# A change to a kernel

A Trainium2 kernel in raw Bass. Each change is traced through the code before it is run; then its result is given, and at the end why.

## The inputs

From the reference program:

~~~python
D_MODEL = 1024
BATCH = 1
SEQ = 512
DEPTH = 2
D_MIX = D_MODEL
D_LRU = D_MIX // 2
H_LRU = 8
LRU_BLK = D_LRU // H_LRU
CONV_W = 4
LRU_C = 8.0
D_NSA = D_MIX - D_LRU
HEAD_DIM = 64
N_HEADS = D_NSA // HEAD_DIM
N_KV = 2
GROUP = N_HEADS // N_KV
KV_W = N_KV * HEAD_DIM
CMP_LEN = 32
CMP_STRIDE = 16
CMP_HID = 256
SLC_BLK = 64
SLC_TOPK = 16
WINDOW = 512
WIN_QBLK = 128
SLC_QBLK = 64
ROPE_THETA = 10000.0
EPS = 1e-6
NEG = -1e30
FORCE_BONUS = 1e4
SCALE = HEAD_DIM ** -0.5
D_IN = 2 * D_LRU + 2 * D_NSA + 6 * KV_W + 3 * N_HEADS
kernel_name = 'hymba_griffin_nsa_hybrid'
F32 = jnp.float32
_drawn_inputs = setup_inputs
def setup_inputs(seed: int = 0) -> dict:
    key = jax.random.key(seed)
    ks = jax.random.split(key, 20)
    nrm = lambda k, shape, scale: jax.random.normal(k, shape, dtype=F32) * scale
    u = jax.random.uniform(ks[7], (DEPTH, D_LRU), dtype=F32, minval=0.9, maxval=0.999)
    a0 = u ** (1.0 / LRU_C)
    return {
        'x': nrm(ks[0], (BATCH, SEQ, D_MODEL), 1.0),
        'norm_g': 1.0 + nrm(ks[1], (DEPTH, D_MODEL), 0.02),
        'w_in': nrm(ks[2], (DEPTH, D_MODEL, D_IN), D_MODEL ** -0.5),
        'conv_w': nrm(ks[3], (DEPTH, CONV_W, D_LRU), CONV_W ** -0.5),
        'conv_b': nrm(ks[4], (DEPTH, D_LRU), 0.02),
        'lru_wa': nrm(ks[5], (DEPTH, H_LRU, LRU_BLK, LRU_BLK), LRU_BLK ** -0.5),
        'lru_ba': nrm(ks[6], (DEPTH, D_LRU), 0.02),
        'lru_wi': nrm(ks[8], (DEPTH, H_LRU, LRU_BLK, LRU_BLK), LRU_BLK ** -0.5),
        'lru_bi': nrm(ks[9], (DEPTH, D_LRU), 0.02),
        'lru_lambda': jnp.log(a0) - jnp.log1p(-a0),
        'cmp_pos_k': nrm(ks[10], (DEPTH, CMP_LEN, HEAD_DIM), 0.1),
        'cmp_pos_v': nrm(ks[11], (DEPTH, CMP_LEN, HEAD_DIM), 0.1),
        'cmp_k_w1': nrm(ks[12], (DEPTH, CMP_LEN * HEAD_DIM, CMP_HID), (CMP_LEN * HEAD_DIM) ** -0.5),
        'cmp_k_w2': nrm(ks[13], (DEPTH, CMP_HID, HEAD_DIM), CMP_HID ** -0.5),
        'cmp_v_w1': nrm(ks[14], (DEPTH, CMP_LEN * HEAD_DIM, CMP_HID), (CMP_LEN * HEAD_DIM) ** -0.5),
        'cmp_v_w2': nrm(ks[15], (DEPTH, CMP_HID, HEAD_DIM), CMP_HID ** -0.5),
        'w_out': nrm(ks[16], (DEPTH, D_MIX, D_MODEL), D_MIX ** -0.5),
        'final_g': 1.0 + nrm(ks[17], (D_MODEL,), 0.02),
    }
def setup_inputs(seed=0):
    import zlib
    import numpy as np
    out = dict(_drawn_inputs(seed))
    spreads = {}
    factors = {'norm_g': 4.944,
     'lru_ba': 8.0,
     'lru_bi': 8.0,
     'cmp_pos_k': 8.0,
     'cmp_pos_v': 3.366,
     'final_g': 2.875}
    for name, (base, spread) in spreads.items():
        noise = np.random.default_rng([zlib.crc32(name.encode()), seed]).standard_normal(out[name].shape)
        drawn = base * np.exp(spread * noise) if base else spread * noise
        out[name] = __import__('jax').numpy.asarray(drawn.astype(out[name].dtype))
    for name, factor in factors.items():
        out[name] = (out[name] * factor).astype(out[name].dtype)
    return out
~~~

## The kernel

This version passes the check below. Parts that the changes do not touch are left out, as marked.

~~~python
from contextlib import ExitStack
import numpy as np
import concourse.bass as bass
from concourse import mybir
F32, F32R, BF16 = mybir.dt.float32, mybir.dt.float32r, mybir.dt.bfloat16
ALU, ACT, AX = mybir.AluOpType, mybir.ActivationFunctionType, mybir.AxisListType
P = 128
D_MODEL, SEQ, DEPTH = 1024, 512, 2
D_LRU = D_NSA = 512
LRU_BLK, CONV_W = 64, 4
HD, N_KV, GROUP = 64, 2, 4
CMP_LEN, CMP_STRIDE, CMP_HID = 32, 16, 256
EPS, BIG = 1e-6, 1e30
KT = D_MODEL // P
TT = SEQ // P
CT = D_LRU // P
NC = SEQ // CMP_STRIDE - CMP_LEN // CMP_STRIDE + 1
NPAIR = CMP_LEN // 2
NBLK = N_KV * NC
NCOL = NBLK + 2
HT = CMP_HID // P
COL_U, COL_GL, COL_Q, COL_GN = 0, 512, 1024, 1536
COL_KC, COL_VC, COL_KS, COL_VS, COL_KW, COL_VW, COL_GATE = 2048, 2176, 2304, 2432, 2560, 2688, 2816
N_GATE, GATE_COLS = 24, 32
PG, PFG, PCW, PCB, PBA, PBI, PLAM, NPAR = 0, 16, 24, 56, 64, 72, 80, 88
N_STAGE, N_RING, N_PT, N_E, N_SWP = 4, 3, 3, 6, 2
N_PAIR_COL = 2 * P
FIRST_PIECES = (5, 6)
ROUND_PIECES = ((3,) * 9 + (2,) + (1,) * 5 + (2,) * 8 + (1,), (4,) * 9 + (3,) + (2,) * 5 + (3,) * 8 + (1,))
X_AHEAD = 3
FIRST, SECOND, LAST = "kc", "vc", "vw"
GROUPS = [(0, 0), (0, 2), (0, 1), (1, 0), (1, 1), (1, 2), (2, 0), (2, 2), (2, 1), (3, 2), (3, 0), (3, 1)]
def group_order(i):
    return [group for group in GROUPS if group[0] == i]
def group_end(key):
    if key[0] == "C":
        return (key[1], 2) if key[2] == 1 else None
    return key[1:3] if key[3:] == (1, key[1]) else None
def probs_before(i, b, pair):
    if i == 0 or (i, b) == (1, 0):
        return []
    if i == 1:
        return [(0, 0, pair), (0, 1, pair)]
    return [(1, 0, pair), (1, 1, pair)] if (i, b) == (2, 0) else [(i, 0, pair)] if b else [(i - 1, 1, pair)]
def score_steps():
    steps = []
    for i in range(TT):
        for b in range(2):
            heads = [(pair, r) for pair in range(2) for r in range(2)]
            n = (4, 2, 1, 1)[i]
            steps += [(i, b, tuple(heads[at:at + n])) for at in range(0, 4, n)]
    return steps
def exp_parts(step, n):
    many = len(step[2])
    if many == 1:
        return [(0, n)]
    return [(at, g) for at in range(n * many // 2, (n + 1) * many // 2) for g in range(N_KV)]
def attention(l):
    rounds = []
    for i, b in GROUPS:
        tiles = [("P", i, b, pair, k) for pair in range(2) for k in range(i + 1)] if b < 2 else [("C", i, pair) for pair in range(2)]
        rounds += [tiles[at:at + 2] for at in range(0, len(tiles), 2)]
    pieces = [("F", ("Z", l, f"gn{r}"), p) for r in range(4) for p in range(KT)]
    pieces += [("F", ("OL", l, j), p) for j in range(KT // 2) for p in range(KT)]
    if l == DEPTH - 1:
        pieces += [("G", l, t, c, p) for t in range(TT - 1) for c in range(2) for p in range(CT)]
    taken = 0
    def fill(n):
# ... lines 69 to 83 left out
        def put(st):
            nonlocal silus
            out.append(st)
            if st[0] == "SG":
                silus += 1
        def finish(n, i):
            due.setdefault(n, []).append(("Y", l, i))
            due.setdefault(n + 2, []).append(("YH", l, "n", i))
            due.setdefault(n + 5, []).append(("YL", l, "n", i))
# ... lines 93 to 127 left out
    turned = {key[1:4]: n for n, tiles in enumerate(rounds) for key in tiles if key[0] == "P"}
    def score(n):
        if not ahead:
            return []
        i, b, heads = ahead[0]
        if any(turned[unit] > n for pair, _ in heads for unit in probs_before(i, b, pair)):
            return []
        return [ahead.pop(0)]
    def exps(step):
        return [("EX", l, step, n) for n in range(2)]
# ... lines 138 to 160 left out
def schedule():
    s = []
    for l in range(DEPTH):
        def z(name, early=()):
            if early:
                s.extend([("ZP", l, name, 0, KT // 2), *((st[0], l, *st[1:]) for st in early), ("ZP", l, name, KT // 2, KT)])
            else:
                s.append(("ZP", l, name, 0, KT))
            s.extend([("Z", l, name), ("HI", l)])
        def c1(kv, *parts):
            s.extend(("C1", l, kv, part) for part in parts)
        def add(*steps):
            s.extend((st[0], l, *st[1:]) for st in steps)
        if l == 0:
            add(*(("XT", m) for m in range(X_AHEAD)))
            for k in range(KT + 4):
                if k + X_AHEAD < KT:
                    add(("XT", k + X_AHEAD))
                if k < KT:
                    add(("ZP", "kc", k, k + 1))
# ... lines 181 to 244 left out
def stem(name):
    return name.rstrip("0123")
def ends_chunk(st):
    return st[0] in ("Z", "ON") or (st[0] == "F" and st[2] == KT - 1)
def chunk_of(st):
    return st[1] if st[0] == "F" else st
# ... lines 251 to 333 left out
    def pieces(key):
        if key[0] in ("ON", "OT"):
            return 2
        return 2 if key[0] == "Z" and stem(key[2]) in ("q", "gn") else 1
    @staticmethod
    def z_keys(key):
        return [key] if key[0] == "Z" else [(key[0], key[1], 2 * key[2] + mm) for mm in range(2)]
    @staticmethod
    def use(uses, key, who, banks):
        def last(bank):
            return max((n for n, u in enumerate(uses) if u[2] == bank), default=-1)
        bank = min(range(banks), key=last)
        uses.append((key, who, bank, last(bank)))
    def freed(self, uses, n):
        who = uses[n][1]
        return who, sum(u[1] == who for u in uses[:n + 1])
def hybrid_trunk(nc, x, norm_g, w_in, conv_w, conv_b, lru_wa, lru_ba, lru_wi, lru_bi, lru_lambda,
# ... lines 351 to 357 left out
    with ctx:
        def sb(name, shape, dt=F32):
            return ctx.enter_context(nc.sbuf_tensor(name, shape, dt))
        def sem(name):
            return ctx.enter_context(nc.semaphore(name))
        def psum(name, n):
            return [ctx.enter_context(nc.psum_tensor(f"{name}{k}", [P, SEQ], F32)) for k in range(n)]
        xT = sb("xT", [P, KT, SEQ])
        h_hi, h_lo = sb("h_hi", [P, KT, SEQ], F32R), sb("h_lo", [P, KT, SEQ], F32R)
        y_hi, y_lo = sb("y_hi", [P, CT, SEQ], F32R), sb("y_lo", [P, CT, SEQ], F32R)
        stage = sb("stage", [P, N_STAGE, KT * P])
        w_hi, w_lo = sb("w_hi", [P, N_RING, KT * P], F32R), sb("w_lo", [P, N_RING, KT * P], F32R)
        probs = sb("probs", [P, 8, SEQ])
        probsT = sb("probsT", [P, N_PT + 1, SEQ])
        q_st = sb("q_st", [P, 8, SEQ], F32R)
        k_st = sb("k_st", [P, 2, 2, SEQ], F32R)
        v_sb = sb("v_sb", [P, 2, TT, P])
        silu_g = sb("silu_g", [P, 4, SEQ])
        cosT, sinT = sb("cosT", [P, SEQ]), sb("sinT", [P, SEQ])
        ident, ones = sb("ident", [P, P]), sb("ones", [P, P])
        ident_b, causal_b = sb("ident_b", [P, 2, P], BF16), sb("causal_b", [P, 2, P], BF16)
        E = sb("E", [P, N_E, SEQ])
        swp = sb("swp", [P, N_SWP, SEQ])
        rstd, pick = sb("rstd", [P, SEQ]), sb("pick", [P, N_GATE])
        gate_w = sb("gate_w", [P, KT, GATE_COLS])
        upad = sb("upad", [P, SEQ + CONV_W - 1])
        cmpb = sb("cmpb", [P, NPAIR * NCOL])
        w_gates = sb("w_gates", [P, CT, 2 * LRU_BLK])
        w2 = sb("w2", [P, 2, HT, HD])
        par, posT = sb("par", [P, NPAR]), sb("posT", [P, 2, DEPTH, NPAIR])
        hb, hid = sb("hb", [P, HT, NCOL]), sb("hid", [P, HT, NBLK])
        halves, fold = sb("halves", [P, CMP_HID]), sb("fold", [P, NCOL])
        kc_bd, vc_sb = sb("kc_bd", [P, N_KV * NC]), sb("vc_sb", [NC, N_KV, HD])
        mask_c, row_ok = sb("mask_c", [P, TT, NC]), sb("row_ok", [P, TT])
        gates = sb("gates", [P, TT, N_GATE])
        mn, rs, coef = sb("mn", [P, 2, N_KV, 4]), sb("rs", [P, 2, 8]), sb("coef", [P, 8])
        mnc, rsc = sb("mnc", [P, TT, 8]), sb("rsc", [P, TT, 8])
        soft = sb("soft", [P, 5, 8])
        nsp, psp = sb("nsp", [P, 8]), sb("psp", [P, 8])
        hba, hbi = sb("hba", [P, 8]), sb("hbi", [P, 8])
        ms, mhalf, rt = sb("ms", [P, TT]), sb("mhalf", [P, TT]), sb("rt", [P, TT])
        x_sq = sb("x_sq", [P, TT])
        par_row, pos_row = E[:, 0, 0:P], E[:, 0, P:2 * P]
        flat = cmpb[:, :].rearrange("p (j c) -> p j c", c=NCOL)
        sc = cmpb[:, 0:TT * 8 * NC].rearrange("p (i h c) -> p i h c", i=TT, c=NC)
        fin_sq, fin_ms, fin_rt = sb("fin_sq", [P, TT, 2]), sb("fin_ms", [P, TT]), sb("fin_rt", [P, TT])
        x_tok = probs[:, :, :].rearrange("p (t a) n -> p t (a n)", t=TT)
        dump = [E[:, 2:4, :], E[:, 4:6, :], silu_g[:, 0:2, :], silu_g[:, 2:4, :]]
        sq_tmp, sq_acc, spread_c = swp[:, 0, :], upad[:, CONV_W - 1:], upad[:, CONV_W - 1:]
        diag = probs[:, 0, :]
        UC, A = [probs[:, 0, :], probs[:, 1, :]], [probs[:, 2, :], probs[:, 3, :]]
        M, IU = [probs[:, 4, :], probs[:, 5, :]], [probs[:, 6, :], probs[:, 7, :]]
        THR, THI, TH, SQ = (probsT[:, n, :] for n in range(4))
        wide_c = probsT[:, N_PT, :]
        yn_hi, yn_lo = q_st[:, 0:GROUP, :], q_st[:, GROUP:2 * GROUP, :]
        z_ps, s_ps, t_ps = psum("z_ps", 2), psum("s_ps", 2), psum("t_ps", 2)
        (o_ps,), (a_ps,) = psum("o_ps", 1), psum("a_ps", 1)
        x_banks = [*t_ps, s_ps[0]]
        o_banks, z_banks, aux_banks = [o_ps, a_ps], [*z_ps, o_ps], [a_ps, s_ps[1]]
        x_in = [sem(f"x_in{c}") for c in range(TT)]
        norm_in, par_in, tab_in, small_in = sem("norm_in"), sem("par_in"), sem("tab_in"), sem("small_in")
        x_turned, x_copied, x_squared, x_mean = sem("x_turned"), sem("x_copied"), sem("x_squared"), sem("x_mean")
        staged = [sem(f"staged{k}") for k in range(N_STAGE)]
        stored = sem("stored")
        hi_split, lo_dve, cmp_used = sem("hi_split"), sem("lo_dve"), sem("cmp_used")
        z_full, z_dve = sem("z_full"), sem("z_dve")
        gates_full, gates_read = sem("gates_full"), sem("gates_read")
        a_full, a_dve, a_act = sem("a_full"), sem("a_dve"), sem("a_act")
        s_full, t_full = sem("s_full"), sem("t_full")
        dve_link, pool_link = sem("dve_link"), sem("pool_link")
        first_consts = sem("first_consts")
        consts, lam_ok, exp_lam, lru_par = sem("consts"), sem("lam_ok"), sem("exp_lam"), sem("lru_par")
        x_new, h_hi_ok, h_lo_ok = sem("x_new"), sem("h_hi_ok"), sem("h_lo_ok")
        squared, sq_added, root_ok, diag_ok = sem("squared"), sem("sq_added"), sem("root_ok"), sem("diag_ok")
        gate_tanh, silu_ok = sem("gate_tanh"), sem("silu_ok")
        conv_ok, a_ok, th_ok, sq_ok, m_ok, root_m = sem("conv_ok"), sem("a_ok"), sem("th_ok"), sem("sq_ok"), sem("m_ok"), sem("root_m")
        ylru_ok, ylru_hi, ylru_lo = sem("ylru_ok"), sem("ylru_hi"), sem("ylru_lo")
        flat_ok, flat_act, hid_in, hid_tanh, hid_ok = sem("flat_ok"), sem("flat_act"), sem("hid_in"), sem("hid_tanh"), sem("hid_ok")
        rot_ok, rope_hi, rope_lo, swapped = sem("rot_ok"), sem("rope_hi"), sem("rope_lo"), [sem(f"swapped{k}") for k in range(N_SWP)]
        cs_sub, cs_exp, cs_ok = sem("cs_sub"), sem("cs_exp"), sem("cs_ok")
# ... lines 438 to 444 left out
        N_CONST = 7
        def wait_z(eng, key):
            before = plan.z[z_no[key]][3]
            if before >= 0:
                who, count = plan.freed(plan.z, before)
                eng.wait_ge(z_free[who], count)
        def wait_aux(eng, key):
            before = plan.aux[aux_no[key]][3]
            if before >= 0:
                who, count = plan.freed(plan.aux, before)
                eng.wait_ge(a_free[who], count)
        def z_bank(key):
            return z_banks[plan.z[z_no[key]][2]]
        def aux_bank(key):
            return aux_banks[plan.aux[aux_no[key]][2]]
        def e_slot(key):
            return E[:, e_no[key] % N_E, :]
        def stage_of(key):
            return stage[:, load_no[key] % N_STAGE, :]
        def gate_part(key):
            return stage_of(key)[:, 0:KT * GATE_COLS].rearrange("p (k n) -> p k n", k=KT)
        def hi_count(n):
            return sum(key[2] != "gate" for key in plan.split[:n + 1])
        def split_into(n):
            key, slot = plan.split[n], n % N_RING
            if key[0] == "OT":
                return [h[:, 2 * key[2]:2 * key[2] + 2, :].rearrange("p a n -> p (a n)") for h in (h_hi, h_lo)]
            return [w_hi[:, slot, :], w_lo[:, slot, :]]
        def fin_half(t, c):
            return xT[:, c * CT:(c + 1) * CT, t * P:(t + 1) * P]
        def per_layer(things, l):
            return len(things) // DEPTH * l
        def wait_low(eng, n):
            eng.wait_ge(lo_dve, n + 1)
        def prob_cols(i, b):
            return b * P if i == 0 else (1 - b) * 2 * P if i == 1 else 0
        def wait_turned(eng, key):
            d = data_no[key]
            eng.wait_ge(pt_dve if d % 2 else pt_act, d // 2 + 1)
        def wait_turn_bank(eng, n):
            if n >= 2:
                old = plan.turns[n - 2]
                if old[1] == "B":
                    eng.wait_ge(spread_ok, plan.coef_no[(old[0], old[2], old[3])] + 1)
                else:
                    wait_turned(eng, old)
        def o_bank(l, i, b):
            return o_banks[group_no[(l, i, b)] % 2]
        def flat_in(eng, l, kv, g):
# ... lines 494 to 500 left out
            for h in range(2):
                for a in range(2):
                    dst = flat[h * HD:(h + 1) * HD, a * 8:a * 8 + 8, g * NC:(g + 1) * NC]
                    if g == 0:
                        ins = eng.activation(dst, tokens[:, h, :, a:a + NC], ACT.Copy)
                    else:
                        ins = eng.tensor_copy(dst, tokens[:, h, :, a:a + NC])
            return ins
        def x_part(eng, c):
            cols = slice(c * 2 * P, (c + 1) * 2 * P)
            eng.dma_start(x_tok[:, :, cols], x[0].rearrange("(t p) n -> p t n", p=P)[:, :, cols]).then_inc(x_in[c], 16)
        def chunk_done(n):
            return z_no[plan.z_keys(plan.split[n])[-1]] + 1
# ... lines 514 to 619 left out
        def _(pool):
            links = [0]
            def link(ins):
                links[0] += 1
                ins.then_inc(pool_link, 1)
                pool.wait_ge(pool_link, links[0])
            link(pool.memset(ident[:, :], 0.0))
            link(pool.affine_select(out=ident[:, :], in_=ident[:, :], compare_op=ALU.not_equal, fill=1.0,
                                    base=0, pattern=[[-1, P]], channel_multiplier=1))
            pool.memset(ones[:, :], 1.0).then_inc(first_consts, 1)
            link(pool.memset(ident_b[:, :, :], 0.0))
            for h in range(2):
                rows = slice(h * HD, (h + 1) * HD)
                link(pool.affine_select(out=ident_b[rows, :, :], in_=ident_b[rows, :, :], compare_op=ALU.not_equal, fill=1.0, base=0,
                                        pattern=[[HD, 2], [-1, P]], channel_multiplier=1))
            gate_rows = ident[:, :].rearrange("p (j n) -> p j n", n=GATE_COLS)[:, :, GATE_COLS - N_GATE:GATE_COLS]
            link(pool.tensor_tensor(pick[:, :], gate_rows[:, 0, :], gate_rows[:, 1, :], ALU.add))
            link(pool.tensor_tensor(pick[:, :], pick[:, :], gate_rows[:, 2, :], ALU.add))
            pool.tensor_tensor(pick[:, :], pick[:, :], gate_rows[:, 3, :], ALU.add).then_inc(consts, 1)
            pool.tensor_tensor(fold[:, :], ident[:, 0:NCOL], ident[:, NCOL:2 * NCOL], ALU.add).then_inc(consts, 1)
            link(pool.memset(causal_b[:, :, :], 0.0))
            for h in range(2):
# ... lines 642 to 655 left out
            def add_square(tag, m):
                n = tag * KT + m
                pool.wait_ge(squared, n + 1)
                if m == 0:
                    pool.tensor_copy(sq_acc, sq_tmp).then_inc(sq_added, 1)
                else:
                    pool.wait_ge(sq_added, n)
                    pool.tensor_tensor(sq_acc, sq_acc, sq_tmp, ALU.add).then_inc(sq_added, 1)
            def root(tag):
                if tag < 0:
                    pool.wait_ge(x_mean, 1)
                else:
                    pool.wait_ge(a_dve, plan.freed(plan.aux, aux_no[("ss", tag)])[1])
                pool.tensor_tensor(rt[:, :], ms[:, :], mhalf[:, :], ALU.pow).then_inc(root_ok, 1)
# ... lines 670 to 682 left out
                        pool.wait_ge(rot_ok, n - N_SWP + 1)
                    if name == "ks" and l >= 1:
                        pool.wait_ge(sq_added, KT * l)
                    for a in range(4):
                        pool.dma_start(swp[32 * a:32 * a + 32, n % N_SWP, :],
                                       e_slot((l, name))[32 * (a ^ 1):32 * (a ^ 1) + 32, :]).then_inc(swapped[n % N_SWP], 16)
                elif kind == "FMEAN":
                    t = st[2]
                    pool.wait_ge(fin_mean, t + 1)
                    pool.tensor_tensor(fin_rt[:, t:t + 1], fin_ms[:, t:t + 1], mhalf[:, 0:1], ALU.pow).then_inc(fin_root, 1)
        @block.scalar
        def _(act):
            def split_hi(n):
                key = plan.split[n]
                if key[2] == "gate":
                    return
                act.wait_ge(staged[load_no[key] % N_STAGE], plan.staged_at[key])
                if key[0] == "OT":
                    act.wait_ge(z_full, z_no[("Z", key[1], f"gn{GROUP - 1}")] + 1)
                elif n >= N_RING:
                    act.wait_ge(z_full, chunk_done(n - N_RING))
                act.activation(split_into(n)[0], stage_of(key), ACT.Copy).then_inc(hi_split, 1)
            def norm_tile(tag, m):
                n = tag * KT + m
                if tag + 1 < DEPTH:
                    col = PG + KT + n
                    act.activation(h_hi[:, m, :], xT[:, m, :], ACT.Copy, scale=par[:, col:col + 1]).then_inc(h_hi_ok, 1)
                if n >= 1:
                    act.wait_ge(sq_added, n)
                act.activation(sq_tmp, xT[:, m, :], ACT.Square).then_inc(squared, 1)
            def rstd_in(tag):
                act.wait_ge(a_full, aux_no[("rb", tag)] + 1)
                act.activation(rstd[:, :], aux_bank(("rb", tag))[:, :], ACT.Copy).then_inc(a_act, 1)
            def evicted(l, name):
                act.wait_ge(z_dve, plan.freed(plan.z, z_no[("Z", l, name)])[1])
            act.dma_start(par_row[PG:PG + DEPTH * KT, :], norm_g.rearrange("l (m p) -> (l m) p", p=P)).then_inc(norm_in, 16)
            x_part(act, 1)
            x_part(act, 3)
            act.wait_ge(a_dve, 1)
            for m in range(KT):
                act.wait_ge(x_copied, m + 1)
                act.activation(h_hi[:, m, :], xT[:, m, :], ACT.Copy, scale=par[:, PG + m:PG + m + 1]).then_inc(h_hi_ok, 1)
                if m in (1, 5):
                    split_hi(m // 4)
                if m == 6:
                    for c in range(TT):
                        act.wait_ge(x_in[c], 16)
                if m >= 6:
                    for t in (2 * m - 12, 2 * m - 11):
                        act.activation(dump[t].rearrange("p a n -> p (a n)"), x_tok[:, t, :], ACT.Square,
                                       accum_out=x_sq[:, t:t + 1]).then_inc(x_squared, 1)
            split_hi(2)
            split = N_RING
            for st in sched:
                kind = st[0]
                if kind == "ON":
                    act.wait_ge(x_new, KT * st[1] + 2 * st[2] + 1)
                    norm_tile(st[1], 2 * st[2])
                if kind in ("ON", "HI") and split < len(plan.split):
                    split_hi(split)
                    split += 1
                if kind == "RB":
                    rstd_in(st[1] - 1)
                if kind == "SOFT0":
                    act.wait_ge(lam_ok, 1)
                    act.activation(soft[:, 2, :], soft[:, 1, :], ACT.Exp, scale=-1.0).then_inc(exp_lam, 1)
                if kind == "TANH":
                    _, l, name = st
                    evicted(l, name)
                    act.activation(silu_g[:, int(name[-1]), :], e_slot((l, name)), ACT.Tanh, scale=0.5).then_inc(gate_tanh, 1)
                elif kind == "GATES":
                    _, l, t = st
                    n = CT * l + t
                    if n >= 1:
                        act.wait_ge(m_ok, n)
                    for h in range(2):
                        act.wait_ge(gates_full, 2 * n + h + 1)
                        for ab, (dst, bias) in enumerate(((THR, hba), (THI, hbi))):
                            of = slice((ab ^ h) * LRU_BLK, ((ab ^ h) + 1) * LRU_BLK)
                            act.activation(dst[h * LRU_BLK:(h + 1) * LRU_BLK, :], t_ps[h][of, :], ACT.Tanh, bias=bias[of, n:n + 1],
                                           scale=0.5).then_inc(gates_read, 1)
                    act.wait_ge(gates_read, 4 * n + 4)
                    if n == 0:
                        act.wait_ge(lru_par, 1)
                    act.activation(A[t % 2], THR, ACT.Exp, bias=nsp[:, n:n + 1], scale=nsp[:, n:n + 1]).then_inc(a_ok, 1)
                    act.activation(TH, THR, ACT.Tanh, bias=psp[:, n:n + 1], scale=psp[:, n:n + 1]).then_inc(th_ok, 1)
                    act.wait_ge(a_ok, n + 1)
                    act.activation(SQ, A[t % 2], ACT.Square).then_inc(sq_ok, 1)
                elif kind == "SQRT":
                    _, l, half = st
                    act.wait_ge(m_ok, CT * l + 2 * half + 2)
                    for t in (2 * half, 2 * half + 1):
                        act.activation(M[t % 2], M[t % 2], ACT.Sqrt, scale=0.25).then_inc(root_m, 1)
                elif kind == "YH" and st[2] == "n":
                    _, l, _, i = st
                    act.wait_ge(ynsa_ok, TT * l + i + 1)
                    act.activation(yn_hi[:, :, i * P:(i + 1) * P],
                                   e_slot((l, f"y{i}")).rearrange("p (r q) -> p r q", r=GROUP),
                                   ACT.Copy).then_inc(ynsa_hi, 1)
                elif kind == "YH":
                    _, l, t = st
                    act.wait_ge(ylru_ok, CT * l + t + 1)
                    if l >= 1 and t == 0:
                        act.wait_ge(z_full, z_no[("OL", l - 1, KT - 1)] + 1)
                    act.activation(y_hi[:, t, :], UC[t % 2], ACT.Copy).then_inc(ylru_hi, 1)
                elif kind == "FLAT":
                    _, l, kv = st
                    flat_in(act, l, kv, 0).then_inc(flat_act, 1)
                elif kind == "C1E":
                    key = ("C1", *st[1:])
                    act.wait_ge(a_full, aux_no[key] + 1)
                    act.activation(halves[:, :], aux_bank(key)[:, 0:CMP_HID], ACT.Copy).then_inc(a_act, 1)
                elif kind == "SILUT":
                    c = 2 * st[1] + st[2]
                    act.wait_ge(hid_in, c + 1)
                    act.activation(hid[:, :, :], hb[:, :, 0:NBLK], ACT.Tanh, scale=0.5).then_inc(hid_tanh, 1)
                elif kind == "RHI":
                    _, l, name = st
# ... lines 801 to 805 left out
                    else:
                        hi = k_st[:, 0 if name == "ks" else 1, 0, :]
                    ins = act.activation(hi, e_slot(st[1:]), ACT.Copy)
                    ins.then_inc(rope_hi, 1)
                elif kind == "TURNE":
# ... lines 811 to 814 left out
                    if name == "gate":
                        act.activation(gates[:, :, :], a_ps[:, 0:TT * N_GATE].rearrange("p (t n) -> p t n", t=TT),
                                       ACT.Tanh, scale=0.5).then_inc(a_act, 1)
                    else:
                        act.activation(v_sb[:, 0 if name == "vs" else 1, :, :],
                                       a_ps[:, :].rearrange("p (t n) -> p t n", t=TT), ACT.Copy).then_inc(a_act, 1)
                elif kind == "CS1":
                    act.wait_ge(cs_sub, st[1] + 1)
                    act.activation(sc[:, :, :, :], sc[:, :, :, :], ACT.Exp, scale=-1.0).then_inc(cs_exp, 1)
                elif kind == "EX":
                    _, l, step, half = st
# ... lines 826 to 835 left out
                    for at, g in exp_parts(step, half):
                        pair, r = heads[at]
                        col = 2 * (2 * pair + r) + g
                        act.wait_ge(min_ok, N_KV * m + g + 1)
                        act.activation(probs[:, 4 * pair + 2 * g + r, c0:c0 + W], s_ps[g][:, at * W:(at + 1) * W], ACT.Exp, scale=-1.0,
                                       bias=mn[:, m % 2, g, at:at + 1], accum_out=rs[:, b, col:col + 1]).then_inc(exp_ok, 1)
                elif kind == "T":
                    key = (st[1], *st[2])
                    if key[1] != "B" and data_no[key] % 2 == 0:
                        n, d, rows = turn_no[key], data_no[key], P if key[1] == "P" else NC
                        act.wait_ge(t_full, n + 1)
                        if d >= N_PT:
                            act.wait_ge(pv_done, d - N_PT + 1)
                        act.activation(probsT[0:rows, d % N_PT, :], t_ps[n % 2][0:rows, :], ACT.Copy).then_inc(pt_act, 1)
                    elif key[1] == "B":
                        l, _, i, b = key
# ... lines 852 to 856 left out
                        else:
                            act.wait_ge(o_done, group_no[(l, i - 1, 1)] + 1)
                        act.activation(spread_c, t_ps[turn_no[key] % 2][:, :], ACT.Copy).then_inc(spread_ok, 1)
                elif kind == "ON":
                    act.wait_ge(x_new, KT * st[1] + 2 * st[2] + 2)
                    norm_tile(st[1], 2 * st[2] + 1)
                elif kind == "GE":
                    _, l, t, c = st
                    act.wait_ge(z_full, z_no[("G", l, t, c)] + 1)
                    act.activation(swp[:, c, :], z_bank(("G", l, t, c))[:, :], ACT.Square, scale=D_MODEL ** -0.5,
                                   accum_out=fin_sq[:, t, c:c + 1]).then_inc(fin_squared, 1)
                elif kind == "FSCALE":
                    t = st[2]
                    act.wait_ge(fin_root, t + 1)
                    act.wait_ge(fin_read, 2 * t + 1)
                    act.activation(fin_half(t, 0), fin_half(t, 0), ACT.Copy, scale=fin_rt[:, t:t + 1]).then_inc(fin_act, 1)
        @block.vector
        def _(dve):
            links = [0]
            def link(ins):
                links[0] += 1
                ins.then_inc(dve_link, 1)
                dve.wait_ge(dve_link, links[0])
            def h_low(tag, m):
                n = (tag + 1) * KT + m
                dve.wait_ge(h_hi_ok, n + 1)
                dve.scalar_tensor_tensor(out=h_lo[:, m, :], in0=xT[:, m, :], scalar=par[:, PG + n:PG + n + 1],
                                         in1=h_hi[:, m, :].bitcast(F32), op0=ALU.mult, op1=ALU.subtract).then_inc(h_lo_ok, 1)
            def split_lo(n):
                key = plan.split[n]
                if key[2] == "gate":
                    dve.wait_ge(staged[load_no[key] % N_STAGE], plan.staged_at[key])
                    if key[1] >= 1:
                        dve.wait_ge(z_full, z_no[("Z", key[1] - 1, "gate")] + 1)
                    scale = par[:, PG + KT * key[1]:PG + KT * (key[1] + 1)].rearrange("p (k a) -> p k a", a=1)
                    dve.tensor_tensor(gate_w[:, :, :], gate_part(key), scale.to_broadcast([P, KT, GATE_COLS]),
                                      ALU.mult).then_inc(lo_dve, 1)
                    return
                dve.wait_ge(hi_split, hi_count(n))
                hi, lo = split_into(n)
                dve.tensor_tensor(lo, stage_of(plan.split[n]), hi.bitcast(F32), ALU.subtract).then_inc(lo_dve, 1)
            def mean_square(tag):
                dve.wait_ge(a_full, aux_no[("ss", tag)] + 1)
                dve.tensor_scalar(ms[:, :], aux_bank(("ss", tag))[:, 0:TT], 1.0 / D_MODEL, EPS, ALU.mult, ALU.add).then_inc(a_dve, 1)
            def diagonal(tag):
                dve.wait_ge(root_ok, tag + 2)
                for t in range(TT):
                    ins = dve.tensor_scalar(diag[:, t * P:(t + 1) * P], ident[:, :], rt[:, t:t + 1], None, ALU.mult)
                ins.then_inc(diag_ok, 1)
            def wait_e(key):
# ... lines 907 to 921 left out
            def projected(st):
# ... lines 923 to 931 left out
                    dst = e_slot((l, name))
                if name == FIRST:
                    dve.wait_ge(a_act, plan.freed(plan.aux, aux_no[("rb", l - 1)])[1])
                if stem(name) == "q":
                    dve.scalar_tensor_tensor(out=dst, in0=z_bank(st)[:, :], scalar=-(HD ** -0.5), in1=rstd[:, :],
                                             op0=ALU.mult, op1=ALU.mult).then_inc(z_dve, 1)
                else:
                    dve.tensor_tensor(dst, z_bank(st)[:, :], rstd[:, :], ALU.mult).then_inc(z_dve, 1)
                dve.wait_ge(z_dve, plan.freed(plan.z, z_no[st])[1])
            lam, LG, RC, S2 = par[:, PLAM:PLAM + 8], soft[:, 0, :], soft[:, 3, :], soft[:, 4, :]
            def lambda_in():
                dve.wait_ge(a_dve, 3)
                dve.tensor_scalar(hba[:, :], par[:, PBA:PBA + 8], 0.5, None, ALU.mult)
                dve.tensor_scalar(hbi[:, :], par[:, PBI:PBI + 8], 0.5, None, ALU.mult)
                link(dve.tensor_scalar(LG, lam, -1.0, None, ALU.mult))
                dve.tensor_tensor(soft[:, 1, :], lam, LG, ALU.max).then_inc(lam_ok, 1)
            def softplus():
                dve.wait_ge(exp_lam, 1)
                link(dve.tensor_scalar(RC, soft[:, 2, :], 2.0, None, ALU.add))
                link(dve.reciprocal(RC, RC))
                link(dve.tensor_tensor(RC, RC, soft[:, 2, :], ALU.mult))
                link(dve.tensor_tensor(S2, RC, RC, ALU.mult))
                link(dve.tensor_scalar(soft[:, 2, :], S2, 1.0 / 19, None, ALU.mult))
                for n in (17, 15, 13, 11, 9, 7, 5, 3):
                    link(dve.scalar_tensor_tensor(out=soft[:, 2, :], in0=soft[:, 2, :], scalar=1.0 / n, in1=S2,
                                                  op0=ALU.add, op1=ALU.mult))
                link(dve.scalar_tensor_tensor(out=RC, in0=soft[:, 2, :], scalar=1.0, in1=RC, op0=ALU.add, op1=ALU.mult))
                link(dve.tensor_scalar(LG, LG, 0.0, None, ALU.max))
                link(dve.scalar_tensor_tensor(out=LG, in0=RC, scalar=2.0, in1=LG, op0=ALU.mult, op1=ALU.add))
                dve.tensor_scalar(nsp[:, :], LG, -4.0, None, ALU.mult)
                link(dve.tensor_scalar(psp[:, :], LG, 4.0, None, ALU.mult))
                dve.tensor_copy(soft[:, 1, :], psp[:, :]).then_inc(lru_par, 1)
            def x_copy(m):
                dve.wait_ge(x_turned, m + 1)
                dve.tensor_copy(xT[:, m, :], x_banks[m % X_AHEAD][:, :]).then_inc(x_copied, 1)
            dve.wait_ge(a_full, aux_no["norm"] + 1)
            dve.tensor_copy(par[:, 0:DEPTH * KT], aux_bank("norm")[:, 0:DEPTH * KT]).then_inc(a_dve, 1)
            dve.wait_ge(a_dve, 1)
            x_copy(0)
            x_copy(1)
            x_copy(2)
            split_lo(0)
            h_low(-1, 0)
            for m in range(3, KT):
                h_low(-1, m - 2)
                x_copy(m)
                if m == 6:
                    split_lo(1)
            h_low(-1, KT - 2)
            h_low(-1, KT - 1)
            dve.wait_ge(x_squared, TT)
            dve.tensor_scalar(ms[:, :], x_sq[:, :], 1.0 / D_MODEL, EPS, ALU.mult, ALU.add).then_inc(x_mean, 1)
            split_lo(2)
            diagonal(-1)
            dve.wait_ge(a_full, aux_no["params"] + 1)
            dve.tensor_copy(par[:, DEPTH * KT:NPAR], aux_bank("params")[:, DEPTH * KT:NPAR]).then_inc(a_dve, 1)
            dve.wait_ge(a_full, aux_no["pos"] + 1)
            dve.tensor_copy(posT[:, :, :, :], aux_bank("pos")[:, 0:2 * DEPTH * NPAIR]
                            .rearrange("p (v l j) -> p v l j", v=2, l=DEPTH)).then_inc(a_dve, 1)
            split = N_RING
            sc3 = sc[:, :, :, :].rearrange("p i h c -> p (i h) c")
            def spread(v):
                return v[:, :, :].rearrange("p i (h a) -> p (i h) a", a=1).to_broadcast([P, TT * 8, NC])
            for st in sched:
                kind = st[0]
                if kind == "ON":
                    _, l, j = st
                    for m in (2 * j, 2 * j + 1):
                        key = ("ON", l, m)
                        dve.wait_ge(z_full, z_no[key] + 1)
                        dve.wait_ge(z_dve, plan.freed(plan.z, z_no[("OL", l, m)])[1])
                        dve.tensor_tensor(xT[:, m, :], xT[:, m, :], z_bank(key)[:, :], ALU.add).then_inc(x_new, 1)
                        if l + 1 < DEPTH and m % 2 == 0:
                            h_low(l, m)
                if kind == "EV":
                    projected(("Z", *st[1:]))
                if kind in ("ON", "LO") and split < len(plan.split):
                    split_lo(split)
                    split += 1
                if kind == "ON" and st[1] + 1 < DEPTH:
                    h_low(st[1], 2 * st[2] + 1)
                if kind == "SG":
                    _, l, name = st
                    sg = silu_g[:, int(name[-1]), :]
                    dve.wait_ge(gate_tanh, plan.silus[(l, name)] + 1)
                    dve.scalar_tensor_tensor(out=sg, in0=sg, scalar=1.0, in1=e_slot((l, name)),
                                             op0=ALU.add, op1=ALU.mult).then_inc(silu_ok, 1)
                elif kind == "SOFT0":
# ... lines 1020 to 1022 left out
                elif kind == "CONV":
# ... lines 1024 to 1028 left out
                    def tap(j):
                        c = PCW + (CONV_W * l + j) * CT + t
                        return upad[:, j:j + SEQ], par[:, c:c + 1]
                    src, w = tap(0)
                    link(dve.tensor_scalar(uc, src, w, par[:, PCB + n:PCB + n + 1], ALU.mult, ALU.add))
                    for j in range(1, CONV_W):
                        src, w = tap(j)
# ... lines 1036 to 1198 left out
                elif kind == "OLE":
                    key = ("OL", *st[1:])
                    dve.wait_ge(z_full, z_no[key] + 1)
                    dve.tensor_tensor(xT[:, st[2], :], xT[:, st[2], :], z_bank(key)[:, :], ALU.add).then_inc(z_dve, 1)
                elif kind == "NORM":
                    mean_square(st[1])
# ... lines 1205 to 1223 left out
        def _(pe):
            def z_piece(key, p):
# ... lines 1226 to 1230 left out
                if key[0] == "Z":
                    out, at, k, first, last = key, p * P, p, p == 0, p == KT - 1
                    x_hi, x_lo = h_hi[:, k, :], h_lo[:, k, :]
                    if key[2] == FIRST:
                        if l >= 1 and p == 0:
# ... lines 1236 to 1250 left out
            def gate_chunk(key):
                n = split_no[key]
                bank = z_bank(key)
                wait_low(pe, n)
                wait_z(pe, key)
                for step in range(KT // 4):
                    for j in range(4):
                        k = 4 * step + j
                        ins = pe.matmul(bank[j * GATE_COLS:(j + 1) * GATE_COLS, :], gate_w[:, k, :], xT[:, k, :],
                                        start=(step == 0), stop=(step == KT // 4 - 1), skip_group_check=True)
                ins.then_inc(z_full, 1)
            def out_piece(l, t, c, k):
                key = ("G", l, t, c)
                bank = z_bank(key)
                if k == 0:
# ... lines 1266 to 1268 left out
                    for m in range(CT):
                        pe.matmul(bank[:, m * P:(m + 1) * P], xT[:, c * CT + m, t * P:(t + 1) * P], ident[:, :], is_transpose=True,
                                  start=(m == 0), stop=False, skip_group_check=True)
                n = split_no[("OT", l, k)]
                pe.wait_ge(hi_split, hi_count(n))
                wait_low(pe, n)
                hi, lo = (y[:, k, t * P:(t + 1) * P] for y in (yn_hi, yn_lo))
                pe.matmul(bank[:, :], hi, h_hi[:, 2 * k + c, :], start=False, stop=False, skip_group_check=True)
                pe.matmul(bank[:, :], lo, h_hi[:, 2 * k + c, :], start=False, stop=False, skip_group_check=True)
                ins = pe.matmul(bank[:, :], hi, h_lo[:, 2 * k + c, :], start=False, stop=(k == CT - 1), skip_group_check=True)
                if k == CT - 1:
                    ins.then_inc(z_full, 1)
            def sum_squares(tag):
                wait_aux(pe, ("ss", tag))
                pe.wait_ge(o_done, per_layer(plan.groups, tag + 1))
                pe.wait_ge(exp_ok, plan.exps[per_layer(plan.steps, tag + 1)])
                pe.wait_ge(sq_added, KT * (tag + 1))
                for t in range(TT):
                    ins = pe.matmul(aux_bank(("ss", tag))[:, t:t + 1], sq_acc[:, t * P:(t + 1) * P], ones[:, 0:1], start=True, stop=True)
                ins.then_inc(a_full, 1)
            def spread_rstd(tag):
                wait_aux(pe, ("rb", tag))
                pe.wait_ge(diag_ok, tag + 2)
                pe.matmul(aux_bank(("rb", tag))[:, :], ones[:, :], diag, start=True, stop=True).then_inc(a_full, 1)
            def scores(l, step):
                i, b, heads = step
# ... lines 1295 to 1316 left out
            def turn(key):
# ... lines 1318 to 1320 left out
                if key[1] == "P":
# ... lines 1322 to 1325 left out
                    for j in range(4):
                        ins = pe.transpose(bank[:, j * P:(j + 1) * P], probs[:, 4 * pair + j, c0:c0 + P], ident[:, :])
                elif key[1] == "C":
                    _, _, i, pair = key
                    pe.wait_ge(cs_ok, l + 1)
                    for j in range(4):
                        ins = pe.transpose(bank[0:NC, j * P:(j + 1) * P], sc[:, i, 2 * (2 * pair + j % 2) + j // 2, :], ident[:, :])
                else:
                    _, _, i, b = key
                    pe.wait_ge(coef_ok, plan.coef_no[(l, i, b)] + 1)
                    for r in range(GROUP):
                        ins = pe.transpose(bank[:, r * P:(r + 1) * P], wide_c[:, r * P:(r + 1) * P], ident[:, :])
                ins.then_inc(t_full, 1)
            def weigh(key):
                l, d = key[0], data_no[key]
                wait_turned(pe, key)
                if key[1] == "P":
                    _, _, i, b, pair, k = key
                    last = pair == 1 and k == i
                else:
                    _, _, i, pair = key
                    b, k, last = 2, 0, pair == 1
                first = pair == 0 and k == 0
                group = group_no[(l, i, b)]
                if first and group >= 2:
                    pe.wait_ge(o_done, group - 1)
                if first and group - per_layer(plan.groups, l) < 2:
                    pe.wait_ge(z_dve, plan.freed(plan.z, z_no[("Z", l, LAST)])[1])
                    pe.wait_ge(a_act, plan.freed(plan.aux, aux_no[("TURN", l, LAST)])[1])
                for g in range(N_KV):
                    if b < 2:
                        v, rows = v_sb[:, b, k, g * HD:(g + 1) * HD], P
                    else:
                        v, rows = vc_sb[:, g, :], NC
                    ins = pe.matmul(o_bank(l, i, b)[g * HD:(g + 1) * HD, pair * N_PAIR_COL:(pair + 1) * N_PAIR_COL], v,
                                    probsT[0:rows, d % N_PT, g * 2 * P:(g + 1) * 2 * P],
                                    start=first, stop=last, skip_group_check=True)
                ins.then_inc(pv_done, 1)
            def turn_x(m):
                if m % 2 == 0:
                    pe.wait_ge(x_in[m // 2], 16)
                if m >= X_AHEAD:
                    pe.wait_ge(x_copied, m - X_AHEAD + 1)
                for t in range(TT):
                    ins = pe.transpose(x_banks[m % X_AHEAD][:, t * P:(t + 1) * P], x_tok[:, t, m * P:(m + 1) * P], ident[:, :])
                ins.then_inc(x_turned, 1)
            def turn_params():
                pe.wait_ge(par_in, 16 * 9)
                pe.transpose(aux_bank("params")[:, 0:NPAR], par_row[0:NPAR, :], ident[0:NPAR, 0:NPAR]).then_inc(a_full, 1)
                wait_aux(pe, "pos")
                n_pos = 2 * DEPTH * NPAIR
                pe.transpose(aux_bank("pos")[:, 0:n_pos], pos_row[0:n_pos, :], ident[0:n_pos, 0:n_pos]).then_inc(a_full, 1)
            n_norm = DEPTH * KT
            pe.wait_ge(first_consts, 1)
            pe.wait_ge(norm_in, 16)
            pe.transpose(aux_bank("norm")[:, 0:n_norm], par_row[0:n_norm, :], ident[0:n_norm, 0:n_norm]).then_inc(a_full, 1)
            for st in sched:
                kind = st[0]
                if kind == "ZP" and st[2] == "gate":
                    gate_chunk(("Z", *st[1:3]))
                elif kind == "ZP":
                    for k in range(*st[3:]):
                        z_piece(("Z", *st[1:3]), k)
                elif kind == "ON":
                    if st[2] == 0:
                        pe.wait_ge(ynsa_lo, TT * (st[1] + 1))
                    for k in range(KT):
                        z_piece(st, k)
                elif kind == "XT":
                    turn_x(st[2])
                elif kind == "PAR":
                    turn_params()
                elif kind == "SS":
                    sum_squares(st[1] - 1)
                elif kind == "RB":
                    spread_rstd(st[1] - 1)
                elif kind == "G":
                    out_piece(*st[1:])
                elif kind == "GATES":
                    _, l, t = st
                    pe.wait_ge(conv_ok, CT * l + t + 1)
                    if t == 0:
                        pe.wait_ge(small_in, 96 * (l + 1))
                    n = CT * l + t
                    for h in range(2):
                        if n >= 1:
                            pe.wait_ge(gates_read, 4 * n - 2 + 2 * h)
                        rows = slice(h * LRU_BLK, (h + 1) * LRU_BLK)
                        pe.matmul(t_ps[h][:, :], w_gates[rows, t, :], UC[t % 2][rows, :], start=True, stop=True).then_inc(gates_full, 1)
                elif kind == "C1":
                    _, l, kv, part = st
                    if part == 0:
                        wait_aux(pe, ("C1", l, kv))
# ... lines 1419 to 1452 left out
                elif kind == "TURN":
# ... lines 1454 to 1458 left out
                    for t in range(TT):
# ... lines 1460 to 1462 left out
                        else:
                            ins = pe.transpose(a_ps[:, t * P:(t + 1) * P], e[:, t * P:(t + 1) * P], ident[:, :])
                    ins.then_inc(a_full, 1)
                elif kind == "CMP":
# ... lines 1467 to 1484 left out
_INS = ["x", "norm_g", "w_in", "conv_w", "conv_b", "lru_wa", "lru_ba", "lru_wi", "lru_bi", "lru_lambda",
        "cmp_pos_k", "cmp_pos_v", "cmp_k_w1", "cmp_k_w2", "cmp_v_w1", "cmp_v_w2", "w_out", "final_g"]
def rope_tables():
    inv = np.float32(1.0) / np.float32(10000.0) ** (np.arange(0, HD, 2, dtype=np.float32) / np.float32(HD))
    ang = (np.arange(SEQ, dtype=np.float32)[:, None] * inv[None, :].astype(np.float32)).astype(np.float32)
    c, s = np.cos(ang).T.astype(np.float32), np.sin(ang).T.astype(np.float32)
    return np.ascontiguousarray(np.concatenate([c] * 4)), np.ascontiguousarray(np.concatenate([s, -s] * 2))
def kernel(**inputs):
    import concourse.bacc as bacc
    from concourse.bass_utils import run_bass_kernel_spmd
    nc = bacc.Bacc("TRN2", target_bir_lowering=False, num_devices=1)
    arrays, args = {}, []
    named = [(name, np.ascontiguousarray(inputs[name])) for name in _INS]
    for name, a in [*named, *zip(("rope_cos", "rope_sin"), rope_tables())]:
        arrays[f"in_{name}"] = a
        args.append(nc.dram_tensor(f"in_{name}", a.shape, mybir.dt.from_np(a.dtype), kind="ExternalInput").ap())
    args.append(nc.dram_tensor("out", (1, SEQ, D_MODEL), F32, kind="ExternalOutput").ap())
    hybrid_trunk(nc, *args)
    return run_bass_kernel_spmd(nc, [arrays], core_ids=[0]).results[0]["out"]
~~~

## The check

Each version is built for the chip and then run in the instruction-level simulator with its race detector on. The run must end, and the outputs must be finite and agree with the reference within bounds. A version can fail by a data race, a semaphore race, a deadlock, NaN or inf, wrong values, a read of memory that it has not written, or a refusal by the build. The simulator fills memory that was never written with NaN and refuses most reads of bytes that still belong to an earlier tile.

## Change 1, to the kernel above

~~~diff
--- before.py
+++ after.py
@@ -396,7 +396,7 @@
         nsp, psp = sb("nsp", [P, 8]), sb("psp", [P, 8])
         hba, hbi = sb("hba", [P, 8]), sb("hbi", [P, 8])
         ms, mhalf, rt = sb("ms", [P, TT]), sb("mhalf", [P, TT]), sb("rt", [P, TT])
-        x_sq = sb("x_sq", [P, TT])
+        x_sq, table = sb("x_sq", [P, TT]), sb("table", [P, 1])
         par_row, pos_row = E[:, 0, 0:P], E[:, 0, P:2 * P]
         flat = cmpb[:, :].rearrange("p (j c) -> p j c", c=NCOL)
         sc = cmpb[:, 0:TT * 8 * NC].rearrange("p (i h c) -> p i h c", i=TT, c=NC)
@@ -718,11 +718,13 @@
             act.dma_start(par_row[PG:PG + DEPTH * KT, :], norm_g.rearrange("l (m p) -> (l m) p", p=P)).then_inc(norm_in, 16)
             x_part(act, 1)
             x_part(act, 3)
+            act.wait_ge(first_consts, 1)
+            act.activation(table[:, :], ones[:, 0:1], ACT.Copy)
             act.wait_ge(a_dve, 1)
             for m in range(KT):
-                act.wait_ge(x_copied, m + 1)
-                act.activation(h_hi[:, m, :], xT[:, m, :], ACT.Copy, scale=par[:, PG + m:PG + m + 1]).then_inc(h_hi_ok, 1)
-                if m in (1, 5):
+                act.wait_ge(x_turned, m + 1)
+                act.activation(h_hi[:, m, :], x_banks[m % X_AHEAD][:, :], ACT.Copy, scale=par[:, PG + m:PG + m + 1]).then_inc(h_hi_ok, 1)
+                if m in (1, 4):
                     split_hi(m // 4)
                 if m == 6:
                     for c in range(TT):
@@ -967,18 +969,11 @@
             dve.wait_ge(a_full, aux_no["norm"] + 1)
             dve.tensor_copy(par[:, 0:DEPTH * KT], aux_bank("norm")[:, 0:DEPTH * KT]).then_inc(a_dve, 1)
             dve.wait_ge(a_dve, 1)
-            x_copy(0)
-            x_copy(1)
-            x_copy(2)
-            split_lo(0)
-            h_low(-1, 0)
-            for m in range(3, KT):
-                h_low(-1, m - 2)
+            for m in range(KT):
                 x_copy(m)
-                if m == 6:
-                    split_lo(1)
-            h_low(-1, KT - 2)
-            h_low(-1, KT - 1)
+                h_low(-1, m)
+                if m in (1, 4):
+                    split_lo(m // 4)
             dve.wait_ge(x_squared, TT)
             dve.tensor_scalar(ms[:, :], x_sq[:, :], 1.0 / D_MODEL, EPS, ALU.mult, ALU.add).then_inc(x_mean, 1)
             split_lo(2)
@@ -1366,6 +1361,7 @@
                     pe.wait_ge(x_in[m // 2], 16)
                 if m >= X_AHEAD:
                     pe.wait_ge(x_copied, m - X_AHEAD + 1)
+                    pe.wait_ge(h_hi_ok, m - X_AHEAD + 1)
                 for t in range(TT):
                     ins = pe.transpose(x_banks[m % X_AHEAD][:, t * P:(t + 1) * P], x_tok[:, t, m * P:(m + 1) * P], ident[:, :])
                 ins.then_inc(x_turned, 1)
~~~

### Trace

1. The diff, hunk by hunk.
   - Hunk 1 adds an SBUF tensor `table` [P, 1], fp32.
   - Hunk 2a adds an ACT wait on `first_consts` and a Copy of `ones[:, 0:1]` into `table`.
   - Hunk 2b changes ACT's first `h_hi` loop. It waits on `x_turned` instead of `x_copied`, reads `x_banks[m % 3]` (PSUM) instead of `xT[:, m, :]`, and moves the second `split_hi` from m = 5 to m = 4.
   - Hunk 3 reorders DVE's start into `x_copy(m)`, `h_low(-1, m)` for m = 0..7, with `split_lo(0)` after m = 1 and `split_lo(1)` after m = 4.
   - Hunk 4 adds a PE wait `h_hi_ok >= m - 2` in `turn_x` for m >= 3.

2. Hunk 1, space.
   - Large tensors: `xT` 16 KiB, `h_hi`/`h_lo` 32, `y_hi`/`y_lo` 16, `stage` 16, `w_hi`/`w_lo` 24, `probs` 16, `probsT` 8, `q_st` 16, `k_st` 8, `v_sb` 4, `silu_g` 8, tables 4, `ident`/`ones` 1, the BF16 pair 1, `E` 12, `swp` 4, `rstd` 2. That is 188 KiB, or 192512 bytes.
   - The remaining printed tensors (`cmpb` 4096, `upad` 2060, `w_gates` 2048, `gate_w`, `w2` and `halves` 1024 each, and the small ones) come to about 15732 bytes.
   - The total is near 208244, against about 208 KiB = 212992 usable. Four more bytes fit, even with rounding of the one tensor.

3. Hunk 2a. `ones` is written by `pool.memset(ones[:, :], 1.0).then_inc(first_consts, 1)`, and ACT waits for 1 before reading it. PE's wait on the same semaphore is a plain `>= 1`, so another waiter changes nothing. `table` is never read afterwards. An ACTIVATE Copy from SBUF to SBUF is legal. Pool reaches that memset without waiting on ACT. Closed.

4. Hunk 4 with 2b: can a bank be overwritten while ACT still reads it? Bank m % 3 is refilled at m + 3.
   - For m = 3, PE waits `x_copied >= 1` and `h_hi_ok >= 1`, so both readers of tile 0 are done.
   - For m = 5 the waits are for 3, which covers tile 2.
   - For m = 7 they are for 5, which covers tile 4.
   - Tiles 5, 6 and 7 stay in banks 2, 0 and 1. Later users are on `t_ps` and `s_ps[0]`, and the first printed ones come after the projections that consume `h_hi` and `h_lo`.

   The refill order holds.

5. Can the loops block each other?
   - PE issues turns 0, 1, 2 without the new wait.
   - ACT handles m = 0, 1, then `split_hi(0)` once staged.
   - DVE handles `x_copy(0)`, `h_low(0)`, `x_copy(1)`, `h_low(1)`, then `split_lo(0)`, which waits for `hi_split` 1 and gets it.
   - In the middle, ACT finishes m = 4 and runs `split_hi(1)`. DVE finishes `h_low(4)` and waits for `hi_split` 2, which arrives.
   - At the end, ACT's m = 6 waits `x_in` 16 from transfers already issued.
   - DVE's wait on `x_squared` 4 comes after m = 7, and ACT supplies it after m = 6 and m = 7.
   - In the printed schedule `ZP kc 0` follows `XT 3`. It needs `lo_dve` 1, hence tiles 0 and 1 only.

   The body of `z_piece` and part of `schedule` are left out. The printed lines show no cycle.

6. Hunk 2b with 3: who reads a PSUM bank at the same time as whom? When PE increments `x_turned` to m + 1, two engines are released by the same value.
   - ACT: `act.wait_ge(x_turned, m + 1)`, then it reads `x_banks[m % X_AHEAD]`.
   - DVE: `dve.wait_ge(x_turned, m + 1)`, then `tensor_copy(xT[:, m, :], x_banks[m % X_AHEAD])`.

   Take m = 0: both read all 512 columns of `t_ps[0]` on 128 partitions. No semaphore runs between them. The Trainium skill's PSUM page says that ScalarE and VectorE touching one bank and quadrant at once collide, reads against reads included, with wrong data and an error. The old loop avoided this because ACT read `xT` after `x_copied`. This is an unordered same-bank pair for each of the eight tiles. Whether the simulator counts two reads as a conflict is not certain from the code, so the next place matters.

7. Hunk 3: is `xT[:, m, :]` complete when `h_low(-1, m)` reads it?
   - The writer is DVE's `dve.tensor_copy(xT[:, m, :], ...).then_inc(x_copied, 1)`.
   - The reader is the next DVE instruction, `scalar_tensor_tensor(out=h_lo[:, m, :], in0=xT[:, m, :], ...)`, and its only wait is `dve.wait_ge(h_hi_ok, n + 1)` with n = m.

   In the old code ACT raised `h_hi_ok` for tile m only after `x_copied >= m + 1`, so that wait also proved the copy complete. In the new code ACT waits only on `x_turned`, so the chain through `x_copied` is gone.

8. Does some other path prove the copy complete?
   - For m = 0, `h_hi_ok` 1 follows ACT's read, which follows `x_turned` 1. `x_copied` appears nowhere in it.
   - For m = 3, the `x_turned` 4 chain includes PE's `x_copied >= 1`, that is tile 0 only.
   - For m = 7 it includes `x_copied >= 5`, tiles 0..4.

   Tile m's own copy is never covered. DVE has no wait on `x_copied`, and no `link` sits between the two instructions. The VectorE page of the Trainium skill says that queue order and the pipeline drain do not make a same-engine read-after-write safe, and that AWS's compiler treats such a pair as needing a semaphore. The kernel follows this elsewhere: `link(...)` around `softplus`, and `dve.wait_ge(z_dve, ...)` after each projection write.

9. Remaining places.
   - `par` is covered for ACT by `a_dve` 1 and for DVE by its own `dve.wait_ge(a_dve, 1)`.
   - `h_low` reads `h_hi` after its `h_hi_ok`, which is sound.
   - The `split_lo` at m = 1 and m = 4 pass indices 0 and 1, matching `split_hi(m // 4)` on ACT. `split_hi(2)` and `split_lo(2)` are unchanged.
   - A PSUM fp32 source for an ACTIVATE with F32R output in SBUF and a [P, 1] scale is legal.
   - Values would be the same if the order held, since `xT` is a plain copy of the bank.

10. Weighing. Build, space and progress look sound. Two orders were lost with `act.wait_ge(x_copied, m + 1)`: DVE's write of `xT[:, m, :]` against DVE's following read, unordered on every schedule from m = 0, and the ACT and DVE reads of one PSUM bank released by the same `x_turned` count. The first is certain and is the kind of pair the race detector watches; the second is also a bank conflict. Stale or wrong values on a chip would be consequences of the race itself. The forecast is a data race at the first tile.

Verdict before the run: it fails with a data race (chance of passing: 7 in 100).

### Result

The version failed with a data race.

~~~text
PsumBankConflict: PSUM bank conflict (core 0): Activation READ(t_ps0) and the earlier DVE READ(t_ps0) both use PSUM bank 4, partitions 0-31, and nothing orders them: the earlier instruction is DVE instruction #2 and engine Activation is only synchronized with DVE instructions through #1.
Prior Instruction I-1525 : DVE TensorCopy wait:S[x_turned]>=1 out=[dt.float32@xT_set:[[4096, 128], [1, 512]]] in=[dt.float32@t_ps0_set:[[512, 128], [1, 512]]]  update:S[x_copied]++1
Current Instruction I-499 : ACT Activation wait:S[x_turned]>=1 out=[dt.float32r@h_hi_set:[[4096, 128], [1, 512]]] in=[dt.float32@t_ps0_set:[[512, 128], [1, 512]], 0, dt.float32@par_set:[[88, 128], [1, 1]], 0] func=ActivationFunctionType.Copy  update:S[h_hi_ok]++1
~~~

## Trying a fix

Steps 6 and 7 found both faults: `x_turned` >= 1 releases ACT's read and DVE #2's read of `t_ps0`, bank 4, and ACT knows DVE only through #1. `x_copy` must wait for `h_hi_ok` before reading and `x_copied` after writing, leaving ACT's direct read alone.

~~~diff
--- before.py
+++ after.py
@@ -966,5 +966,7 @@
             def x_copy(m):
                 dve.wait_ge(x_turned, m + 1)
+                dve.wait_ge(h_hi_ok, m + 1)
                 dve.tensor_copy(xT[:, m, :], x_banks[m % X_AHEAD][:, :]).then_inc(x_copied, 1)
+                dve.wait_ge(x_copied, m + 1)
             dve.wait_ge(a_full, aux_no["norm"] + 1)
             dve.tensor_copy(par[:, 0:DEPTH * KT], aux_bank("norm")[:, 0:DEPTH * KT]).then_inc(a_dve, 1)
~~~

For each tile, ACT reads the bank first, DVE copies after `h_hi_ok` m + 1, and `h_low` reads `xT` after `x_copied` m + 1. ACT's loop waits for nothing from tile m's copy, so the new waits close no cycle; PE refills a bank after both counts. No space is added. The remaining risk is in left-out lines, such as `z_piece` and the first schedule steps, and looks small. Chance of passing: 89 in 100.

The patched version passed the check.

The patched version passed, but was not run on a chip. The patch cures both pairs; no run tested its two waits apart, and no message showed the `xT` race. "ACT's loop waits for nothing from tile m's copy" is false from three tiles later: `pe.wait_ge(x_copied, m - X_AHEAD + 1)` precedes that turn. The order still runs by tile. Given up is the overlap of the two reads; PE's `h_hi_ok` wait is now implied.

## Why change 1 failed

The deciding rule is on the PSUM page of the Trainium skill: two engines may not access one bank and quadrant at once, reads against reads included. Before the change ACT took its source in this loop from `xT` after `x_copied`, so the loop did not touch the bank.

A chip would be exposed too: the skill page reports the collision error and wrong data for overlapping ScalarE and VectorE reads.

The trace in hindsight. Step 6 found the reported pair, but step 10 put another fault before it. The `xT` pair is unordered, as step 10 says, but step 10 gave it too much weight in the forecast: `h_low(-1, 0)` waits for `h_hi_ok` 1, raised by ACT's read, so the check meets the bank pair first. Step 6's doubt whether two reads count is settled by the message.

Steps 7 and 8 hold in the code: tile m's own copy is not covered. Step 4's later bank users and step 5's `lo_dve` need rested on partly left-out code.

To carry over. When a second engine's source moves from an SBUF copy to the PSUM bank itself, check that the two readers of that bank are ordered, and which other waits relied on the semaphore that was dropped.
